# A change to a kernel

A Trainium2 kernel in raw Bass. Each change is traced through the code before it is run; then its result is given, and at the end why.

## The inputs

From the reference program:

~~~python
D_MODEL = 1024
BATCH = 1
SEQ = 256
DEPTH = 2
HEAD_DIM = 64
N_ATTN_HEADS = 8
N_KV_HEADS = 2
GQA_GROUP = N_ATTN_HEADS // N_KV_HEADS
ATTN_WIDTH = N_ATTN_HEADS * HEAD_DIM
KV_WIDTH = N_KV_HEADS * HEAD_DIM
ROPE_DIM = HEAD_DIM // 4
ROPE_THETA = 500000.0
DILATED_PATTERNS = ((128, 1), (512, 4), (2048, 16))
ATTN_BLOCK = 128
SSM_HEAD_DIM = 64
SSM_HEADS = 16
SSM_INNER = SSM_HEADS * SSM_HEAD_DIM
SSM_GROUPS = 2
D_STATE = 128
CONV_WIDTH = 4
CHUNK = 128
CONV_CH = SSM_INNER + 2 * SSM_GROUPS * D_STATE
MIX_WIDTH = ATTN_WIDTH + SSM_INNER
Q_END = ATTN_WIDTH
K_END = Q_END + KV_WIDTH
V_END = K_END + KV_WIDTH
Z_END = V_END + SSM_INNER
XBC_END = Z_END + CONV_CH
IN_PROJ = XBC_END + SSM_HEADS
FFN_HIDDEN = ((8 * D_MODEL + 3 * 256 - 1) // (3 * 256)) * 256
EPS = 1e-5
DEPTH_2 = 4
N_HEADS = D_MODEL // HEAD_DIM
D_FF = 2816
NORM_EPS = 1e-6
N_MIXERS = 3
REL_BUCKETS = 32
REL_MAX_DIST = 1024
QBLK = 128
A_KV_HEADS = 2
A_WINDOW = 128
B_KV_GROUPS = 4
CMP_LEN = 32
def setup_inputs(seed=0):
    out = dict(first_inputs(seed))
    for name, value in second_inputs(seed + 1).items():
        if name != "x":
            out[name + "_2"] = value
    return out
def setup_inputs(seed=0):
    import zlib
    import numpy as np
    out = dict(_drawn_inputs(seed))
    spreads = {}
    factors = {}
    for name, (base, spread) in spreads.items():
        noise = np.random.default_rng([zlib.crc32(name.encode()), seed]).standard_normal(out[name].shape)
        drawn = base * np.exp(spread * noise) if base else spread * noise
        out[name] = __import__('jax').numpy.asarray(drawn.astype(out[name].dtype))
    for name, factor in factors.items():
        out[name] = (out[name] * factor).astype(out[name].dtype)
    return out
~~~

## The kernel

This version passes the check below. Parts that the changes do not touch are left out, as marked.

~~~python
import math
from contextlib import ExitStack
import numpy as np
import concourse.bass as bass
from concourse import mybir
F32 = mybir.dt.float32
F32R = mybir.dt.float32r
I32 = mybir.dt.int32
ALU = mybir.AluOpType
ACT = mybir.ActivationFunctionType
AX_X = mybir.AxisListType.X
P = 128
# ... lines 13 to 98 left out
    def __init__(self, kind, block=0, layer=0, half=0, j=0):
        self.kind, self.block, self.layer, self.half, self.j = kind, block, layer, half, j
def plan_stages():
    st = []
    for l in range(2):
        st.append(Stage("hybrid", layer=l))
# ... lines 105 to 111 left out
KINDS = {
    "hybrid": (14, 20, 4, 4),
    "A": (5, 9, 8, 8),
    "B": (11, 19, 16, 8),
    "C": (12, 16, 8, 8),
}
DUPS = {"hybrid": 2, "A": 2, "B": 8, "C": 0}
# ... lines 119 to 121 left out
OUT_SLOTS = {"hybrid": 6, "A": 4, "B": 4, "C": 4}
def build_block(nc, T, out, stages):
    a = b = units = pairs = proj = gains = dups = outs = pre = post = 0
    for k, s in enumerate(stages):
        s.k = k
        s.a0, s.b0, s.unit0, s.pair0, s.proj0 = a, b, units, pairs, proj
# ... lines 128 to 130 left out
        post += s.kind in ("A", "B", "C") or (s.kind == "ffn" and s.block == 2)
# ... lines 132 to 136 left out
        else:
            n = KINDS[s.kind]
            proj, a, units, pairs = proj + n[0], a + n[1], units + n[2], pairs + n[3]
            gains += s.kind != "hybrid"
# ... lines 141 to 143 left out
    with ctx:
# ... lines 145 to 181 left out
        probs = [ar(at, 768).rearrange("p (h c) -> p h c", h=2) for at in (15360, 16128, 6144)]
# ... lines 183 to 231 left out
        den = sm(8).rearrange("p (b c) -> p b c", b=2)
        rden = sm(8).rearrange("p (b c) -> p b c", b=2)
        esink = sm(8).rearrange("p (b c) -> p b c", b=2)
# ... lines 235 to 267 left out
        score_ready, soft_ready, exp_ready, rden_ready, prob_ready = sem("score_ready"), sem("soft_ready"), sem("exp_ready"), sem("rden_ready"), sem("prob_ready")
# ... lines 269 to 287 left out
        def slot_sources(s, i):
            w_in = {"hybrid": "w_in", "A": "a_w_in_2", "B": "b_w_in_2", "C": "c_w_in_2"}[s.kind]
            w_out = {"hybrid": "w_out", "A": "a_w_out_2", "B": "b_w_out_2", "C": "c_w_out_2"}[s.kind]
            l = s.layer if s.kind == "hybrid" else s.j if s.kind == "A" else 0
            n_proj = KINDS[s.kind][0]
            n_all = KINDS[s.kind][1]
            n_out = OUT_SLOTS[s.kind]
            if i < n_proj:
                c0, width = proj_columns(s, i)
                src = T[w_in][l].rearrange("(k p) n -> p k n", p=P)[:, :, c0:c0 + width]
# ... lines 298 to 305 left out
        def proj_columns(s, i):
            if s.kind == "hybrid":
# ... lines 308 to 310 left out
            if s.kind == "B" and i == 10:
                return 2560, 48
            if s.kind == "B" and i < 6:
                return 256 * (4, 5, 0, 1, 2, 3)[i], 256
            if s.kind == "A":
# ... lines 316 to 319 left out
        def slot_words(s, i):
            return proj_columns(s, i)[1] if i < KINDS[s.kind][0] else 256
        def a_view(buf, n):
            return buf[:, n % 2, :].rearrange("p (k n) -> p k n", k=8)
        def stage_slot(n):
            for s in stages:
                if s.kind != "final" and s.a0 <= n < s.a0 + (FT if s.kind == "ffn" else KINDS[s.kind][1]):
                    return s, n - s.a0
            return None, 0
        def hi_slot_a(act, n, width=256, par=None):
            par = n % 2 if par is None else par
# ... lines 331 to 339 left out
        def lo_slot_a(dve, n, width=256, par=None):
            par = n % 2 if par is None else par
# ... lines 342 to 353 left out
        def ahead_a(split, eng, n):
            s, i = stage_slot(n)
            if s is not None:
# ... lines 357 to 385 left out
        def pre_col(s):
            if s.kind == "hybrid":
# ... lines 388 to 393 left out
        def eps_of(s):
            return EPS1 if s.kind == "hybrid" or (s.kind == "ffn" and s.block == 1) or s.kind == "final" else EPS2
# ... lines 396 to 415 left out
        def pre_act(act, s):
# ... lines 417 to 427 left out
            if s.k and stages[s.k - 1].kind in ("A", "C"):
# ... lines 429 to 438 left out
        def pre_dve(dve, s):
# ... lines 440 to 447 left out
            if s.kind == "B":
# ... lines 449 to 460 left out
        def added_norm(s):
            return not (s.kind == "hybrid" or (s.kind == "ffn" and s.block == 1))
        def wait_out(eng, s, t, c):
# ... lines 464 to 467 left out
            else:
                eng.wait_ge(a_used, s.a0 + KINDS[s.kind][1])
# ... lines 470 to 479 left out
        def post_dve(dve, s):
            def half(v, t, c):
                return v[:, t, c * 512:(c + 1) * 512]
            if not added_norm(s):
                for t in range(NT):
                    for c in range(2):
                        wait_out(dve, s, t, c)
                        if s.kind == "ffn":
                            ins = nc.vector.scalar_tensor_tensor(half(x, t, c), acc[:, 2 * t + c, :], rstdx[:, t:t + 1], half(x, t, c),
                                                                 ALU.mult, ALU.add)
                        else:
                            ins = nc.vector.tensor_tensor(half(x, t, c), acc[:, 2 * t + c, :], half(x, t, c), ALU.add)
# ... lines 492 to 495 left out
            for t in range(NT):
# ... lines 497 to 502 left out
                for c in range(2):
                    nc.vector.scalar_tensor_tensor(half(x, t, c), half(xn, t, c), rstdy[:, t:t + 1], half(x, t, c),
                                                   ALU.mult, ALU.add).then_inc(x_ready[t], 1)
# ... lines 506 to 538 left out
        def down_pe(lhs_hi, lhs_lo, w_hi, w_lo, start, stop):
            for t in range(NT):
                for c in range(2):
                    for i, (l, w) in enumerate(((lhs_hi, w_hi), (lhs_hi, w_lo), (lhs_lo, w_hi))):
# ... lines 543 to 564 left out
        def ffn_last_pe(pe, s):
            def bank_pe(pm, t, c, stop):
                w = slice(c * 512, (c + 1) * 512)
                for i, (l, r) in enumerate(((h_hi, hi_b), (h_hi, lo_b), (h_lo, hi_b))):
# ... lines 569 to 659 left out
        def mixer_sync(sp, s):
            if s.kind == "B":
# ... lines 662 to 665 left out
            for i in range(KINDS[s.kind][1]):
# ... lines 667 to 671 left out
            if s.kind != "hybrid":
                load_gain(sp, s, post_gain(s))
        def proj_modes(s):
            return {"hybrid": [{"q": "f", "kv": "m", "xbc": "f"}.get(kind, "t") for kind, _ in HY_SLOTS], "A": "fmfff",
                    "B": "ffff" + "ff" + "f" + "t" + "f" + "t" + "t", "C": "fft" * 4}[s.kind]
        def proj_pe(pe, s, i):
# ... lines 678 to 693 left out
            for job in jobs:
                o0, c0, w = job[1:4]
                for kt in range(KT):
                    wh, wl = w_hi[:, kt, c0:c0 + w], w_lo[:, kt, c0:c0 + w]
# ... lines 698 to 720 left out
        def by_token(out, bank, func=ACT.Copy, factor=None):
            for t in range(NT):
                ins = nc.scalar.activation(out[:, t, :], bank[:, t, :], func, scale=(rstdx if factor is None else factor)[:, t:t + 1])
            return ins
        def out_pe(pe, s, slots):
            n_out = OUT_SLOTS[s.kind]
            first = s.a0 + KINDS[s.kind][1] - n_out
            for r in slots:
                n = first + r
                if s.kind == "hybrid" and r >= 2:
# ... lines 731 to 742 left out
        def last_out_pe(s, n, r):
            for t in range(NT):
                for c in range(2):
                    for e in range(2):
# ... lines 747 to 750 left out
                        for i, (l, w) in enumerate(((l_hi, w_hi), (l_hi, w_lo), (l_lo, w_hi))):
# ... lines 752 to 755 left out
        def out_split(split, eng, s, slots=None):
            n_out = OUT_SLOTS[s.kind]
            first = s.a0 + KINDS[s.kind][1] - n_out
            for r in slots or range(0 if s.kind == "hybrid" else 2, n_out):
                if split is lo_slot_a and r == n_out - 1:
                    continue
                ahead_a(split, eng, first + r + 2)
        def unit(s, w):
            if s.kind == "hybrid":
                g = 2 * w // (H1 // KV1)
                return w, 0, kT1[:, g, :], (v1, g * HD, g * HD), C("dilated").unsqueeze(1).broadcast_to([P, 2, 384])
            if s.kind == "A":
                g = 2 * w // 8
                return w, 0, kT2[:, g, :], (v2, g * HD, g * HD), bias[:, 2 * w:2 * w + 2, :]
            if s.kind == "B":
# ... lines 771 to 774 left out
        def branches(s):
            return 2 if s.kind == "B" else 1
        def n_units(s):
            return KINDS[s.kind][2]
        def scores_pe(pe, s, w):
            g = s.unit0 + w
            u, _, kt, _, _ = unit(s, w)
            q = qT1 if s.kind == "hybrid" else qT2
            if g >= 2:
                pe.wait_ge(soft_ready, g - 1)
            for hh in range(2):
                r = slice(64 * hh, 64 * hh + 64)
                bank = acc[:, 2 * (g % 2) + hh, :]
# ... lines 788 to 790 left out
        def turn_probs_pe(pe, s, w):
            g = s.unit0 + w
            pe.wait_ge(prob_ready, g + 1)
            if g >= 1:
                pe.wait_ge(pt_act, g)
            for hh in range(2):
                for t in range(NT):
                    mm = nc.tensor.transpose(gu[:, 0, hh * 256 + t * P:hh * 256 + (t + 1) * P],
                                             probs[g % 3][:, hh, t * P:(t + 1) * P], ident)
            mm.then_inc(pt_ready, 1)
            if split_units(s, w) > 1:
                pe.wait_ge(pt_dve, split_units(s, w) - 1)
            for hh in range(2):
                mm = nc.tensor.transpose(gu[:, 1, hh * P:(hh + 1) * P], probs[g % 3][:, hh, 256:384], ident)
            mm.then_inc(pt_ready, 1)
        def values_pe(pe, s, w):
            g = s.unit0 + w
            u, br, _, (v, c0, c1), _ = unit(s, w)
# ... lines 809 to 811 left out
            pe.wait_ge(pt_dve, split_units(s, w))
            if br == 0 and o >= 2:
                pe.wait_ge(o_lo, o - 1)
            for hh, c in ((0, c0), (1, c1)):
                r = slice(64 * hh, 64 * hh + 64)
                bank = tp[r, o % 2, :]
                last = br == nb - 1
                cmp_too = s.kind == "B" and last
                nc.tensor.matmul(bank[:, 0:256], v[:, 0, c:c + HD], probT[:, g % 2, hh * 256:(hh + 1) * 256],
                                 start=(br == 0), stop=False)
                mm = nc.tensor.matmul(bank[:, 128:256], v[:, 1, c:c + HD], probT[:, g % 2, 512 + hh * P:512 + (hh + 1) * P],
                                      start=False, stop=(last and not cmp_too))
                if cmp_too:
                    head = 2 * u + hh
# ... lines 826 to 831 left out
        def first_scores_pe(pe, s):
            last = KINDS[s.kind][0] - (s.kind != "B")
# ... lines 834 to 838 left out
        def attention_pe(pe, s):
            W = n_units(s)
            for k in attention_steps(s):
# ... lines 842 to 845 left out
                if k == 1:
                    if s.kind == "hybrid":
# ... lines 848 to 850 left out
                if k in (W, W + 1) and s.kind != "hybrid":
                    pe.wait_ge(soft_ready, s.unit0 + W)
                    out_pe(pe, s, (k - W,))
                if k == 0:
                    proj_done(pe, s.proj0 + KINDS[s.kind][0] - 2)
                    proj_done(pe, s.proj0 + KINDS[s.kind][0] - 1)
                if 0 <= k - 2 < W:
                    values_pe(pe, s, k - 2)
        def attention_act(act, s, steps):
            W, nb = n_units(s), branches(s)
            for k in steps:
                if 0 <= k - 2 < W:
                    g = s.unit0 + k - 2
                    act.wait_ge(pt_ready, 2 * split_units(s, k - 2) - 1)
                    nc.scalar.activation(probT[:, g % 2, 0:512], gu[:, 0, :], ACT.Copy).then_inc(pt_act, 1)
                if k < W:
                    g = s.unit0 + k
                    b, prob = g % 2, probs[g % 3]
                    act.wait_ge(soft_ready, g + 1)
                    for hh in range(2):
                        nc.scalar.activation(prob[:, hh, 0:128], prob[:, hh, 0:128], ACT.Exp,
                                             bias=nmax[:, b, 2 * hh:2 * hh + 1], accum_out=den[:, b, 2 * hh:2 * hh + 1])
                        ins = nc.scalar.activation(prob[:, hh, 128:384], prob[:, hh, 128:384], ACT.Exp,
                                                   bias=nmax[:, b, 2 * hh + 1:2 * hh + 2], accum_out=den[:, b, 2 * hh + 1:2 * hh + 2])
                    if s.kind == "A":
                        ins = nc.scalar.activation(esink[:, b, :], sarg[:, b, :], ACT.Exp)
                    ins.then_inc(exp_ready, 1)
                if k > W and s.kind != "hybrid":
                    out_split(hi_slot_a, act, s, (k - W - 1,))
                if 0 <= k - 2 < W and (k - 2) % nb == nb - 1:
                    u = (k - 2) // nb
                    o = s.pair0 + u
                    act.wait_ge(o_ready, o + 1)
                    nc.scalar.activation(oT_hi[:, u, :], tp[:, o % 2, 0:256], ACT.Copy).then_inc(o_hi, 1)
        def soft_dve(dve, s, k):
            g = s.unit0 + k
            b, prob = g % 2, probs[g % 3]
            dve.wait_ge(score_ready, g + 1)
            nc.vector.scalar_tensor_tensor(prob, acc[:, 2 * b:2 * b + 2, 0:384], HD ** -0.5, unit(s, k)[4],
                                           ALU.mult, ALU.add)
            dve.drain()
            soft_max_dve(dve, s, k)
        def soft_max_dve(dve, s, k):
            g = s.unit0 + k
            b, prob = g % 2, probs[g % 3]
            if s.kind == "A":
                nc.vector.tensor_tensor(prob[:, :, 128:256], prob[:, :, 128:256],
                                        C("window").unsqueeze(1).broadcast_to([P, 2, P]), ALU.add)
                dve.drain()
            n4 = nmax[:, b, :].rearrange("p (h t) -> p h t", h=2)
            for t, (c0, c1) in enumerate(((0, 128), (128, 384))):
                ins = nc.vector.tensor_reduce(n4[:, :, t:t + 1], prob[:, :, c0:c1], AX_X, ALU.max, negate=True)
            if s.kind == "A":
                dve.drain()
                sk = sinks[:, s.j, 2 * k:2 * k + 2].unsqueeze(2).broadcast_to([P, 2, 2])
                nk = nsinks[:, s.j, 2 * k:2 * k + 2].unsqueeze(2).broadcast_to([P, 2, 2])
                nc.vector.tensor_tensor(n4, n4, nk, ALU.min)
                dve.drain()
                ins = nc.vector.tensor_tensor(sarg[:, b, :].rearrange("p (h t) -> p h t", h=2), n4, sk, ALU.add)
            ins.then_inc(soft_ready, 1)
        def rden_dve(dve, s, w):
            g = s.unit0 + w
            b = g % 2
            dve.wait_ge(exp_ready, g + 1)
            if s.kind == "A":
                nc.vector.tensor_tensor(den[:, b, :], den[:, b, :], esink[:, b, :], ALU.add)
                dve.drain()
            ins = nc.vector.reciprocal(rden[:, b, :], den[:, b, :])
            if s.kind == "B":
                dve.drain()
                r4 = rden[:, b, :].rearrange("p (h t) -> p h t", h=2)
                u, br = w // 2, w % 2
                gt = gates.rearrange("p t (h c) -> p h t c", c=3)[:, 2 * u:2 * u + 2, :, 1 + br]
                ins = nc.vector.tensor_tensor(r4, r4, gt, ALU.mult)
            ins.then_inc(rden_ready, 1)
        def normalise_pool(pool, s):
            for w in range(n_units(s)):
                g = s.unit0 + w
                pool.wait_ge(rden_ready, g + 1)
                prob, r4 = probs[g % 3], rden[:, g % 2, :].rearrange("p (h t) -> p h t", h=2)
                for t, (c0, c1) in enumerate(((0, 128), (128, 384))):
                    ins = nc.gpsimd.tensor_tensor(prob[:, :, c0:c1], prob[:, :, c0:c1],
                                                  r4[:, :, t:t + 1].broadcast_to([P, 2, c1 - c0]), ALU.mult)
                ins.then_inc(prob_ready, 1)
        def attention_dve(dve, s, steps):
            W, nb = n_units(s), branches(s)
            for k in steps:
                if k == 1:
                    rden_dve(dve, s, 0)
                if k < W:
                    soft_dve(dve, s, k)
                if 0 <= k - 2 < W:
                    g = s.unit0 + k - 2
                    dve.wait_ge(pt_ready, 2 * split_units(s, k - 2))
                    nc.vector.tensor_copy(probT[:, g % 2, 512:768], gu[:, 1, 0:256]).then_inc(pt_dve, 1)
                if 0 <= k - 3 < W and (k - 3) % nb == nb - 1:
                    u = (k - 3) // nb
                    o = s.pair0 + u
                    dve.wait_ge(o_hi, o + 1)
                    nc.vector.tensor_tensor(oT_lo[:, u, :], tp[:, o % 2, 0:256], oT_hi[:, u, :].bitcast(F32),
                                            ALU.subtract).then_inc(o_lo, 1)
                if 1 <= k - 1 < W:
                    rden_dve(dve, s, k - 1)
                if k > W and s.kind != "hybrid":
                    out_split(lo_slot_a, dve, s, (k - W - 1,))
        def dup_keys(act, kt, tiles):
            for c in tiles:
                src, dst = (slice(0, 64), slice(64, 128)) if c % 2 == 0 else (slice(64, 128), slice(0, 64))
                act.dma_start(kt[dst, c, :], kt[src, c, :]).then_inc(k_dup, 16)
        def half_keys(kt, c, bank):
            low, high = slice(0, 64), slice(64, 128)
            nc.vector.tensor_tensor(kt[low, c, :], bank[low, 0:256], rb[low, :], ALU.mult)
            return nc.vector.tensor_tensor(kt[high, c + 1, :], bank[high, 0:256], rb[high, :], ALU.mult)
        def evac_A(i):
            c = max(i - 1, 0)
            def q(bank):
                return scaled(qT2[:, 2 * c:2 * c + 2, :], bank)
            def kv(bank):
                half_keys(kT2, 0, bank)
                return token_values(v2[:, :, 0:128], bank)
            return kv if i == 1 else q
        def token_values(v, bank):
            for t in range(NT):
                ins = nc.vector.tensor_scalar(v[:, t, :], bank[:, 256 + t * P:256 + (t + 1) * P], rstdx[:, t:t + 1], None, ALU.mult)
            return ins
        def evac_C(i):
            r = i // 3
            def qk(bank):
                return scaled((qT2, kT2)[i % 3][:, 2 * r:2 * r + 2, :], bank)
            def v(bank):
                return by_token(v2[:, :, 256 * r:256 * r + 256], bank.rearrange("p (t d) -> p t d", t=2))
            return v if i % 3 == 2 else qk
        def scored(s, p):
            w = p - 5 if s.kind == "A" else 2 * (p // 6) + p % 2 if p % 6 > 3 else -1
            return w if 0 <= w < n_units(s) else None
        def unit_slots(s, w):
            r = w // 2
            if s.kind == "A":
                return ((r + 1 if r else 0), 1), 1
            return (3 * r, 3 * r + 1), 3 * r + 2
        turn_flat = tp[:, :, :].rearrange("p b c -> p (b c)")[:, 0:768]
        def score_banks(s, w):
            late = s.kind == "A" and w >= 5
            return (gu[:, 0, :], gu[:, 1, :]) if late else (acc[:, 2 * (w % 2), :], acc[:, 2 * (w % 2) + 1, :])
        def woven_units(s, w):
            return sum(n_units(r) for r in stages[:s.k] if r.kind in ("A", "C")) + w + 1
        def split_units(s, w):
            return sum(n_units(r) for r in stages[:s.k] if r.kind in ("hybrid", "B")) + w + 1
        def last_early(s):
            return 4 if s.kind == "A" else n_units(s) - 1
        def woven_scores_pe(pe, s, w):
            g = s.unit0 + w
            u, _, kt, _, _ = unit(s, w)
            for i in unit_slots(s, w)[0]:
                proj_done(pe, s.proj0 + i)
            if s.kind == "A" and w == 0:
                pe.wait_ge(k_dup, 16 * (s.dup0 + DUPS[s.kind]))
            if w > last_early(s):
                proj_done(pe, s.proj0 + KINDS[s.kind][0] - 2)
                proj_done(pe, s.proj0 + KINDS[s.kind][0] - 1)
# ... lines 1011 to 1013 left out
            for hh in range(2):
                r = slice(64 * hh, 64 * hh + 64)
                bank = score_banks(s, w)[hh]
# ... lines 1017 to 1019 left out
        def woven_turn_pe(pe, s, w):
            g = s.unit0 + w
            pe.wait_ge(prob_ready, g + 1)
# ... lines 1023 to 1026 left out
            for hh in range(2):
                for t in range(NT):
                    nc.tensor.transpose(tp[:, 0, hh * 256 + t * P:hh * 256 + (t + 1) * P],
                                        probs[g % 3][:, hh, t * P:(t + 1) * P], ident)
            for hh in range(2):
                mm = nc.tensor.transpose(tp[:, 1, hh * P:(hh + 1) * P], probs[g % 3][:, hh, 256:384], ident)
            mm.then_inc(pt_whole, 1)
        def woven_values_pe(pe, s, w):
            g = s.unit0 + w
            _, _, _, (v, c0, c1), _ = unit(s, w)
            proj_done(pe, s.proj0 + unit_slots(s, w)[1])
            pe.wait_ge(pt_act, g + 1)
            for hh, c in ((0, c0), (1, c1)):
                bank = tp[slice(64 * hh, 64 * hh + 64), 1, :]
                nc.tensor.matmul(bank[:, 256:512], v[:, 0, c:c + HD], probT[:, g % 2, hh * 256:(hh + 1) * 256],
                                 start=True, stop=False)
                mm = nc.tensor.matmul(bank[:, 384:512], v[:, 1, c:c + HD], probT[:, g % 2, 512 + hh * P:512 + (hh + 1) * P],
                                      start=False, stop=True)
            mm.then_inc(o_ready, 1)
        def middle_pe(pe, s, p):
            if scored(s, p - 3) is not None:
                woven_values_pe(pe, s, scored(s, p - 3))
            if scored(s, p) is not None:
                woven_scores_pe(pe, s, scored(s, p))
        def end_pe(pe, s, p):
            if scored(s, p - 2) is not None:
                woven_turn_pe(pe, s, scored(s, p - 2))
# ... lines 1054 to 1078 left out
        def woven_out_pe(pe, s, r):
            i = KINDS[s.kind][0] + r
# ... lines 1081 to 1083 left out
            if r == 0:
                pe.wait_ge(soft_ready, s.unit0 + last_early(s) + 1)
# ... lines 1086 to 1092 left out
                        l_hi, l_lo = oT_hi[:, k, t * P:(t + 1) * P], oT_lo[:, k, t * P:(t + 1) * P]
                        w_hi, w_lo = hi_a[:, n % 2, w], lo_a[:, n % 2, w]
                        nc.tensor.matmul(acc[:, 2 * t + c, :], l_hi, w_hi, start=(k == 0), stop=False)
                        nc.tensor.matmul(acc[:, 2 * t + c, :], l_hi, w_lo, start=False, stop=False)
                        mm = nc.tensor.matmul(acc[:, 2 * t + c, :], l_lo, w_hi, start=False, stop=False)
                if e == 1:
                    mm.then_inc(a_used, 1)
                end_pe(pe, s, 2 * i + e)
        def ac_pe(pe, s):
            pre_pe(pe, s)
            n_proj = KINDS[s.kind][0]
            for i in range(n_proj):
                if i < 2:
                    proj_pe(pe, s, i)
                else:
                    woven_proj_pe(pe, s, i)
            for r in range(3):
                woven_out_pe(pe, s, r)
            out_pe(pe, s, (3,))
        def tokens_first(s, i):
            return proj_modes(s)[i] == "t"
        def ac_act(act, s):
            evac = evac_A if s.kind == "A" else evac_C
            n_proj, n_all = KINDS[s.kind][0], KINDS[s.kind][1]
            pre_act(act, s)
            rows_act(act, s)
            for i in range(1, n_all):
                for h in range(2):
                    p = 2 * i + h
                    if scored(s, p - 3) is not None:
                        turned_act(act, s, scored(s, p - 3))
                    if h == 0 and i <= n_proj and tokens_first(s, i - 1):
                        evacuate(act, s, i - 1, evac(i - 1))
                    if s.kind == "A" and p == 4:
                        proj_done(act, s.proj0 + 1)
                        dup_keys(act, kT2, (0, 1))
                    if scored(s, p - 1) is not None:
                        exp_act(act, s, scored(s, p - 1))
                    if scored(s, p - 3) is not None:
                        values_act(act, s, scored(s, p - 3))
                    if h == 0:
                        ahead_a(hi_slot_a, act, s.a0 + i + 1)
            post_act(act, s)
        def turned_act(act, s, w):
            g = s.unit0 + w
            act.wait_ge(pt_whole, woven_units(s, w))
            nc.scalar.activation(probT[:, g % 2, :], turn_flat, ACT.Copy).then_inc(pt_act, 1)
        def values_act(act, s, w):
            act.wait_ge(o_ready, s.pair0 + w + 1)
            nc.scalar.activation(oT_hi[:, w, :], tp[:, 1, 256:512], ACT.Copy).then_inc(o_hi, 1)
        def exp_act(act, s, w):
            g = s.unit0 + w
            b, prob = g % 2, probs[g % 3]
            act.wait_ge(soft_ready, g + 1)
            for hh in range(2):
                nc.scalar.activation(prob[:, hh, 0:128], prob[:, hh, 0:128], ACT.Exp,
                                     bias=nmax[:, b, 2 * hh:2 * hh + 1], accum_out=den[:, b, 2 * hh:2 * hh + 1])
                ins = nc.scalar.activation(prob[:, hh, 128:384], prob[:, hh, 128:384], ACT.Exp,
                                           bias=nmax[:, b, 2 * hh + 1:2 * hh + 2], accum_out=den[:, b, 2 * hh + 1:2 * hh + 2])
            if s.kind == "A":
                ins = nc.scalar.activation(esink[:, b, :], sarg[:, b, :], ACT.Exp)
            ins.then_inc(exp_ready, 1)
        def ahead_act(act, s, i):
            act.wait_ge(a_used, s.a0 + i + 1)
            ahead_a(hi_slot_a, act, s.a0 + i + 2)
        def ac_dve(dve, s):
            evac = evac_A if s.kind == "A" else evac_C
            n_proj, n_all = KINDS[s.kind][0], KINDS[s.kind][1]
            pre_dve(dve, s)
            dve.wait_ge(rb_ready, s.pre + 1)
            for i in range(1, n_all):
                for h in range(2):
                    p = 2 * i + h
                    if h == 0 and i <= n_proj and not tokens_first(s, i - 1):
                        evacuate(dve, s, i - 1, evac(i - 1))
# ... lines 1168 to 1181 stand in the diff
                                    ALU.subtract).then_inc(o_lo, 1)
        def woven_soft_dve(dve, s, w):
            g = s.unit0 + w
            b, prob = g % 2, probs[g % 3]
            late = s.kind == "A" and w > last_early(s)
            scores = gu[:, :, 0:384] if late else acc[:, 2 * (w % 2):2 * (w % 2) + 2, 0:384]
            dve.wait_ge(score_ready, g + 1)
            nc.vector.scalar_tensor_tensor(prob, scores, HD ** -0.5, unit(s, w)[4], ALU.mult, ALU.add)
            dve.drain()
            soft_max_dve(dve, s, w)
        def evac_B(i):
            def q(bank):
                return scaled(qT2[:, 2 * i - 4:2 * i - 2, :], bank)
            def c(bank):
                return scaled(craw[:, i, :, :], bank)
            def k(bank):
                br = (i - 6) // 2
                half_keys(kT2, 4 * br, bank[:, 0:256])
                return half_keys(kT2, 4 * br + 2, bank[:, 256:512])
            def v(bank):
                br = (i - 7) // 2
                return by_token(v2b[:, :, 256 * br:256 * br + 256], bank.rearrange("p (t d) -> p t d", t=2))
            def g(bank):
                return by_token(gexp.rearrange("p (t c) -> p t c", t=2), bank.rearrange("p (t d) -> p t d", t=2)[:, :, 0:48],
                                ACT.Exp, nrstdx)
            return c if i < 2 else q if i < 6 else g if i == 10 else (k, v)[i % 2]
        def shift_rows(act, m):
            for g in range(BG):
                src = craw[64 * (g % 2):64 * (g % 2) + 64, m, g // 2, :]
                act.dma_start(zsh[0:64, g, 0:256], src).then_inc(zsh_full, 16)
                act.dma_start(zsh[64:128, g, 0:255], src[:, 1:256]).then_inc(zsh_full, 16)
        def b_pe(pe, s):
            pre_pe(pe, s)
            for i in range(11):
                proj_pe(pe, s, i)
            proj_done(pe, s.proj0 + 10)
            for m in range(2):
                pe.wait_ge(z_lo, m + 1)
                for q in range(2):
                    n = s.a0 + 11 + 2 * m + q
                    pe.wait_ge(a_lo, n + 1)
                    for kk in range(8):
                        j = 8 * q + kk
                        c = slice(64 * (j % 4), 64 * (j % 4) + 64)
                        xh, xl = oT_hi[:, 4 * m + j // 4, c], oT_lo[:, 4 * m + j // 4, c]
                        wh, wl = a_view(hi_a, n)[:, kk, :], a_view(lo_a, n)[:, kk, :]
                        for l, w in ((xh, wh), (xh, wl), (xl, wh)):
                            mm = nc.tensor.matmul(tp[0:64, m, 0:256], l, w, start=(j == 0 and l is xh and w is wh),
                                                  stop=(j == CJ - 1 and l is xl))
                    mm.then_inc(a_used, 1)
            for m in range(2):
                pe.wait_ge(cmp_hid, m + 1)
                for e in range(2):
                    mm = nc.tensor.transpose(acc[:, m, 64 * e:64 * e + 64], hidt[0:64, m, e * P:(e + 1) * P], ident[0:64, 0:64])
                mm.then_inc(hid_turned, 1)
            pe.wait_ge(w2_full, 64)
            pe.wait_ge(hid_out, 1)
            for e in range(2):
                mm = nc.tensor.matmul(gu[:, 0, 0:64], w2dup[:, 0, e, :], hid2[:, 64 * e:64 * e + 64],
                                      start=(e == 0), stop=(e == 1))
            mm.then_inc(cmp_kv, 1)
            pe.wait_ge(hid_rep, 1)
            hr = hidr.rearrange("p (e g c) -> p e g c", e=2, g=BG)
            for g in range(BG):
                for e in range(2):
                    mm = nc.tensor.matmul(gu[:, 1, g * HD:(g + 1) * HD], hr[:, e, g, :], w2dup[:, 1, e, 0:HD],
                                          start=(e == 0), stop=(e == 1))
            mm.then_inc(cmp_kv, 1)
            pe.wait_ge(ckv_out, 2)
            for t in range(NT):
                for u in range(8):
                    c = 256 * t + 32 * u
                    mm = nc.tensor.matmul(gu[:, 0, c:c + 32], qT2[:, u, t * P:(t + 1) * P], kcd[:, u // 2, :, :],
                                          start=True, stop=True)
# ... lines 1256 to 1314 left out
        def b_dve(dve, s):
# ... lines 1316 to 1319 left out
            for i in range(11):
# ... lines 1321 to 1323 left out
                if i in (2, 4):
# ... lines 1325 to 1327 left out
                    for g in range(BG):
                        src = zsh[:, g, :].rearrange("p (n c) -> p c n", c=CMP_STRIDE)
                        for half in range(2):
                            pos = cols[:, 1, 48 + 16 * m + 8 * half:48 + 16 * m + 8 * half + 8].unsqueeze(2).broadcast_to([P, 8, 16])
                            ins = nc.vector.tensor_tensor(z4[:, 8 * half:8 * half + 8, g, :], src[:, 0:16:2, half:half + 16],
                                                          pos, ALU.add)
# ... lines 1334 to 1345 left out
            nc.vector.tensor_scalar(gexp, gexp, 1.0, None, ALU.add)
            dve.drain()
            nc.vector.reciprocal(gates, gexp.rearrange("p (t c) -> p t c", t=2))
# ... lines 1349 to 1359 left out
            for t in range(NT):
                nc.vector.scalar_tensor_tensor(p4[:, t, :, 0:16], gu[:, 0, 256 * t:256 * t + 256].rearrange("p (h c) -> p h c", h=NH),
                                               HD ** -0.5, C("cmpbias")[:, 16 * t:16 * t + 16].unsqueeze(1).broadcast_to([P, NH, 16]),
                                               ALU.mult, ALU.add)
# ... lines 1364 to 1376 left out
            for t in range(NT):
                nc.vector.tensor_reduce(dn[:, t, :].unsqueeze(2), p4[:, t, :, 0:16], AX_X, ALU.add)
# ... lines 1379 to 1381 left out
            nc.vector.reciprocal(cden, cden)
# ... lines 1383 to 1528 left out
        def hybrid_dve(dve, s):
# ... lines 1530 to 1533 left out
            def rope(r):
# ... lines 1535 to 1542 left out
                if r:
                    ins = nc.vector.tensor_tensor(raw, t1, t2, ALU.add)
                else:
                    nc.vector.tensor_tensor(kT1[0:64, 0, :], t1[0:64, 0, :], t2[0:64, 0, :], ALU.add)
                    ins = nc.vector.tensor_tensor(kT1[64:128, 1, :], t1[64:128, 0, :], t2[64:128, 0, :], ALU.add)
# ... lines 1548 to 1556 left out
            def taps(i):
                dve.wait_ge(tap3, 6 * L + i + 1)
                for tap in range(3):
                    for e in range(2):
                        k = 2 * i + e
                        ins = nc.vector.scalar_tensor_tensor(conv[:, k, :], upad[:, k, tap:tap + 256],
                                                             col(0, 4 * CT * L + CT * tap + k), conv[:, k, :],
                                                             ALU.mult, ALU.add)
# ... lines 1565 to 1569 left out
            def softplus():
                proj_done(dve, s.proj0 + HY_SLOTS.index(("dt", 0)))
                nc.vector.tensor_tensor(th(dt_x), th(dt_raw), dtb[:, L, :].unsqueeze(1).broadcast_to([P, 2, 16]), ALU.add)
# ... lines 1573 to 1577 left out
                nc.vector.tensor_scalar(dt_w, dt_u, 1.0, None, ALU.add).then_inc(dt_one, 1)
                dve.drain()
                nc.vector.tensor_scalar(dt_e, dt_w, 1.0, None, ALU.is_equal)
                nc.vector.tensor_scalar(dt_d, dt_w, -1.0, None, ALU.add)
                dve.drain()
                nc.vector.tensor_tensor(dt_d, dt_d, dt_e, ALU.add)
                dve.drain()
                nc.vector.reciprocal(dt_d, dt_d)
                dve.wait_ge(dt_log, L + 1)
                nc.vector.tensor_tensor(dt_e, dt_e, dt_ln, ALU.add)
# ... lines 1588 to 1592 left out
                nc.vector.scalar_tensor_tensor(dt, dt_x, 0.0, dt_e, ALU.max, ALU.add)
# ... lines 1594 to 1625 left out
            for c in range(NT):
                for q4 in range(4):
                    dve.wait_ge(row_ps, 8 * L + 4 * c + q4 + 1)
                    for e in range(4):
                        h = 4 * q4 + e
                        ins = nc.vector.scalar_tensor_tensor(mTs[c][:, h, :], acc[:, q4, e * P:(e + 1) * P],
                                                             cs[:, 16 * c + h:16 * c + h + 1], C("negtri"),
                                                             ALU.subtract, ALU.add)
# ... lines 1634 to 1642 left out
            for c in range(NT):
# ... lines 1644 to 1646 left out
                nc.vector.tensor_tensor(y[:, c, :], banks[:, :, :].rearrange("p g n -> p (g n)"), y[:, c, :], ALU.add)
                if c == 1:
# ... lines 1649 to 1652 left out
                    nc.vector.tensor_tensor(y[:, 1, :], y[:, 1, :], xs[:, 1, :], ALU.add)
# ... lines 1654 to 1664 left out
        def rsqrt_pool(pool, rs, at, ss, eps, more=0.0):
            n = rs.shape[1]
            nc.gpsimd.tensor_scalar(ms[:, at:at + n], ss, eps, more, ALU.add, ALU.add)
            pool.drain()
            return nc.gpsimd.tensor_tensor(rs, ms[:, at:at + n], mhalf[:, 0:n], ALU.pow)
        def pre_pool(pool, s):
# ... lines 1671 to 1673 left out
            if s.kind == "ffn" and added_norm(s):
                nc.gpsimd.tensor_scalar(eps_y, ssx, 4 * EPS2, 4 * EPS2 * EPS2, ALU.mult, ALU.add)
# ... lines 1676 to 1696 left out
        def final_pe(pe, s):
# ... lines 1698 to 1700 left out
            for b, bank in enumerate(flip_banks()):
                nc.tensor.matmul(bank, C("flip"), bias_rev[:, 2 * b:2 * b + 2, :], start=True, stop=True).then_inc(flip_ready, 1)
        def flip_out(copy, b):
            bank = flip_banks()[b].rearrange("p (h c) -> p h c", h=2)
            for c0, src in ((0, P), (P, 0), (2 * P, P)):
                ins = copy(bias[:, 2 * b:2 * b + 2, c0:c0 + P], bank[:, :, src:src + P])
# ... lines 1707 to 1735 left out
            yield rows[32:48, 1, :], T["ssm_norm"].rearrange("l (k c) -> (l k) c", c=P)
            yield rows[48:80, 1, :], T["b_cmp_pos_2"][0].rearrange("m (j l) d -> (m j) (l d)", l=2)
            for i in range(2):
                yield rows[0:96, 2 + i, :], T["norm_g_2"][2 * i:2 * i + 2].rearrange("l g (k c) -> (l g k) c", c=P)
            yield posb.bitcast(I32), T["positions"][0].partition_broadcast(P)
            for dst, name in ((dtb, "dt_bias"), (alog, "a_log"), (dskip, "d_skip"), (sinks, "a_sinks_2")):
                yield dst, T[name].partition_broadcast(P)
            yield rtab[0:NBUCKET, :], T["rel_bias_2"]
        LOADS = 17
        ROWS = (120, 80, 96, 96)
        def setup_pe(pe):
            pe.wait_ge(loaded, 16 * LOADS)
            for k, r in enumerate(ROWS):
                mm = nc.tensor.transpose(tp[:, 0, k * P:k * P + r], rows[0:r, k, :], ident[0:r, 0:r])
            mm.then_inc(cols_ps, 1)
            nc.tensor.matmul(tp[0:NH, 1, 0:384], rtab[0:NBUCKET, :], C("bucket", NBUCKET), start=True, stop=True).then_inc(rows_ps, 1)
        def setup_dve_(dve):
            nc.vector.memset(mhalf, -0.5)
            nc.vector.memset(ones, 1.0)
            dve.wait_ge(loaded, 16 * LOADS)
            posf, ang = setup_t[:, 0, :], setup_t[:, 1, :]
            nc.vector.tensor_copy(posf, posb.bitcast(I32))
            dve.drain()
            nc.vector.tensor_scalar(ang, posf, C("invf"), None, ALU.mult)
            dve.drain()
            two_pi = (6.28125, 0.0019340515136719, 1.2556659146e-6)
            nc.vector.tensor_scalar(setup_t[:, 3, :], ang, math.pi / 2, None, ALU.add)
            nc.vector.tensor_copy(setup_t[:, 2, :], ang)
            dve.drain()
            arg, turns_ = setup_t[:, 2:4, :], setup_t[:, 4:6, :]
            magic = 1.5 * 2.0 ** 23
            nc.vector.tensor_scalar(turns_, arg, 1.0 / (2 * math.pi), magic, ALU.mult, ALU.add)
            dve.drain()
            nc.vector.tensor_scalar(turns_, turns_, magic, None, ALU.subtract)
            dve.drain()
            for part in two_pi:
                nc.vector.scalar_tensor_tensor(arg, turns_, -part, arg, ALU.mult, ALU.add)
                dve.drain()
            nc.vector.tensor_scalar(arg, arg, 3.1415925, -3.1415925, ALU.min, ALU.max).then_inc(angles, 1)
            dve.wait_ge(cols_ps, 1)
            for k, r in enumerate(ROWS):
                nc.vector.tensor_copy(cols[:, k, 0:r], tp[:, 0, k * P:k * P + r])
            nc.vector.tensor_scalar(nsinks, sinks, -1.0, None, ALU.mult).then_inc(setup_dve, 1)
            dve.wait_ge(rows_ps, 1)
            nc.vector.tensor_tensor(bias_row[0:NH, :], tp[0:NH, 1, 0:384], C("future", NH), ALU.add).then_inc(bias_row_ready, 1)
            lo_slot_a(dve, 0)
        def setup_act_(act):
            act.wait_ge(loaded, 16 * LOADS)
            nc.scalar.activation(apos, alog, ACT.Exp)
            act.wait_ge(angles, 1)
            nc.scalar.activation(sin, setup_t[:, 2, :], ACT.Sin)
            nc.scalar.activation(cos, setup_t[:, 3, :], ACT.Sin).then_inc(setup_act, 1)
            for n in range(2):
                hi_slot_a(act, n)
        block = ctx.enter_context(nc.Block())
        @block.sync
        def _(sp):
            for dst, src in setup_loads():
                sp.dma_start(dst, src).then_inc(loaded, 16)
            for s in stages:
                {"ffn": ffn_sync, "final": final_sync}.get(s.kind, mixer_sync)(sp, s)
            for t in range(NT):
                sp.wait_ge(x_ready[t], 2 * len(stages))
            sp.dma_start(out[0].rearrange("(t p) d -> p t d", p=P), x[:, :, :]).then_inc(stored, 16)
            sp.wait_ge(stored, 16)
        @block.gpsimd
        def _(pool):
            if any(s.kind == "final" for s in stages):
                pool.wait_ge(bias_row_ready, 1)
                pool.dma_start(scratch, bias_row[0:NH, :]).then_inc(scratch_out, 16)
                pool.wait_ge(scratch_out, 16)
            for s in stages:
                if s.kind == "final":
                    pool.wait_ge(final_sq, 2)
# ... lines 1810 to 1816 stand in the diff
                    for c in range(NT):
                        pool.wait_ge(ssm_sq, 2 * s.layer + c + 1)
                        o = slice(4 + 2 * c, 6 + 2 * c)
                        nc.gpsimd.tensor_scalar(ms[:, o], ssg[:, 2 * c:2 * c + 2], float(SSM_GROUPS) / SSM_INNER, EPS1, ALU.mult, ALU.add)
                        pool.drain()
                        nc.gpsimd.tensor_tensor(rstd[:, o], ms[:, o], mhalf[:, 0:2], ALU.pow).then_inc(rstd_ready, 1)
                if added_norm(s):
                    post_pool(pool, s)
        @block.scalar
        def _(act):
            setup_act_(act)
            for s in stages:
                {"ffn": ffn_act, "final": final_act, "hybrid": hybrid_act, "B": b_act}.get(s.kind, ac_act)(act, s)
        @block.vector
        def _(dve):
            setup_dve_(dve)
            for s in stages:
                {"ffn": ffn_dve, "final": final_dve, "hybrid": hybrid_dve, "B": b_dve}.get(s.kind, ac_dve)(dve, s)
        @block.tensor
        def _(pe):
            setup_pe(pe)
            for s in stages:
                {"ffn": ffn_pe, "final": final_pe, "hybrid": hybrid_pe, "B": b_pe}.get(s.kind, ac_pe)(pe, s)
NAMES = ("x", "positions", "norm_mix", "w_in", "conv_w", "conv_b", "dt_bias", "a_log", "d_skip", "ssm_norm", "w_out",
         "norm_ffn", "w_gate", "w_up", "w_down", "final_norm", "rel_bias_2", "norm_g_2", "ffn_w_in_2", "ffn_w_out_2",
         "a_w_in_2", "a_w_out_2", "a_sinks_2", "b_w_in_2", "b_w_out_2", "b_cmp_pos_2", "b_cmp_w1_2", "b_cmp_w2_2",
         "c_w_in_2", "c_w_out_2")
def kernel(**inputs):
    import concourse.bacc as bacc
    from concourse.bass_utils import run_bass_kernel_spmd
    nc = bacc.Bacc("TRN2", target_bir_lowering=False, num_devices=1)
    arrays = {f"in_{n}": np.ascontiguousarray(inputs[n]) for n in NAMES}
    arrays["in_constants"] = constants()
    T = {n[3:]: nc.dram_tensor(n, a.shape, mybir.dt.from_np(a.dtype), kind="ExternalInput").ap() for n, a in arrays.items()}
    out = nc.dram_tensor("out", (1, SEQ, D), F32, kind="ExternalOutput").ap()
    build_block(nc, T, out, plan_stages())
    return run_bass_kernel_spmd(nc, [arrays], core_ids=[0]).results[0]["out"]
~~~

## The check

Each version is built for the chip and then run in the instruction-level simulator with its race detector on. The run must end, and the outputs must be finite and agree with the reference within bounds. A version can fail by a data race, a semaphore race, a deadlock, NaN or inf, wrong values, a read of memory that it has not written, or a refusal by the build. The simulator fills memory that was never written with NaN and refuses most reads of bytes that still belong to an earlier tile. The race detector takes semaphore waits and drains, with what follows from them, as order. Queue order serves between TensorE's matmuls and transposes, except in the row-tile case below; on another engine it does not order a compute instruction's write after an earlier compute instruction's read, whatever the distance. It also counts as data races, when nothing orders them, two engines on one PSUM bank and 32-partition quadrant, reads included; two matmuls from different row tiles of one tiling mode into one bank and quadrant; and two Pool instructions in which different Q7 cores both read or both write the same 16 partitions, the cores being counted from each operand's start partition. A wait on an engine's compute instruction covers its earlier compute instructions. Most reads of SBUF or PSUM bytes last written under another tensor's name are refused, padding included.

## Change 1, to the kernel above

~~~diff
--- before.py
+++ after.py
@@ -1168,14 +1168,26 @@
                     if h == 1:
                         ahead_a(lo_slot_a, dve, s.a0 + i + 1)
                     if scored(s, p - 1) is not None:
-                        if scored(s, p - 3) is not None:
-                            dve.wait_ge(prob_ready, s.unit0 + scored(s, p - 3) + 1)
-                        rden_dve(dve, s, scored(s, p - 1))
+                        normalise_dve(dve, s, scored(s, p - 1))
                     if scored(s, p - 3) is not None:
                         values_dve(dve, s, scored(s, p - 3))
                     if scored(s, p) is not None:
                         woven_soft_dve(dve, s, scored(s, p))
             post_dve(dve, s)
+        def normalise_dve(dve, s, w):
+            g = s.unit0 + w
+            b, prob = g % 2, probs[g % 3]
+            dve.wait_ge(exp_ready, g + 1)
+            if s.kind == "A":
+                nc.vector.tensor_tensor(den[:, b, :], den[:, b, :], esink[:, b, :], ALU.add)
+                dve.drain()
+            nc.vector.reciprocal(rden[:, b, :], den[:, b, :])
+            dve.drain()
+            for hh in range(2):
+                for t, (c0, c1) in enumerate(((0, 128), (128, 384))):
+                    ins = nc.vector.tensor_scalar(prob[:, hh, c0:c1], prob[:, hh, c0:c1], rden[:, b, 2 * hh + t:2 * hh + t + 1],
+                                                  None, ALU.mult)
+            ins.then_inc(prob_ready, 1)
         def values_dve(dve, s, w):
             dve.wait_ge(o_hi, s.pair0 + w + 1)
             nc.vector.tensor_tensor(oT_lo[:, w, :], tp[:, 1, 256:512], oT_hi[:, w, :].bitcast(F32),
@@ -1810,7 +1822,7 @@
                     rsqrt_pool(pool, rstdy, 0, ssx, EPS1).then_inc(rstdf_ready, 1)
                     continue
                 pre_pool(pool, s)
-                if s.kind in KINDS:
+                if s.kind in ("hybrid", "B"):
                     normalise_pool(pool, s)
                 if s.kind == "hybrid":
                     skip_pool(pool, s)
~~~

### Trace

1. Hunks in order.
 - Hunk 1, in `ac_dve` (A and C stages): drops `dve.wait_ge(prob_ready, ...)` for the unit two positions earlier, and replaces `rden_dve` by `normalise_dve`.
 - Same hunk, new `normalise_dve`: waits on `exp_ready`; adds `esink` to `den` for A; writes `rden[:, b, :]`; scales four slices of `probs[g % 3]` in place; increments `prob_ready` once. It does not name `rden_ready`.
 - Hunk 2, in the Pool block: `normalise_pool` runs only for `"hybrid"` and `"B"`, instead of every kind in `KINDS`.
 - Touched: `den`, `rden`, three `probs` buffers, and semaphores `exp_ready`, `prob_ready`, `rden_ready`. No PSUM and no new space.

2. Operands of `normalise_dve`. `tensor_scalar` takes `prob[:, hh, 0:128]` or `[:, hh, 128:384]`, with a `[P, 1]` scalar `rden[:, b, 2*hh+t : +1]`. Index `2*hh+t` runs 0 to 3 in a 4-column row. The exponentials put their sums in `den[:, b, 2*hh]` and `2*hh+1`, so the halves match. The Trainium skill's Vector engine page allows a `[P, 1]` scalar read per partition. All operands are fp32 in SBUF, start at partition 0, and input and output coincide exactly. Legal, with right values.

3. Same-engine ordering inside it. Is `rden` read before the reciprocal lands? `nc.vector.reciprocal(...)` is followed by `dve.drain()`, and the same page says a same-engine read after write needs more than the automatic flush, so this explicit drain matters. For A, the `den` sum is also drained before the reciprocal. The exponentials and their accumulators are covered by `exp_ready >= g + 1`. The read-after-write suspicion closes on these drains.

4. The removed wait: what did it protect? It kept the reciprocal from overwriting `rden[:, g % 2]` while Pool still read it for unit g-2. In A and C no Pool reader remains. The reader is now DVE itself: unit g-2's four scalings precede at least unit g-1's drains, in `woven_soft_dve` or in `normalise_dve`, before unit g writes the same `rden` half. In A, unit 0 at p=6, unit 1 at p=7 and unit 2 at p=8 each carry a drain after their reciprocal. The last units 6 and 7, at p=12 and 13, have the drain of `normalise_dve(6)` between unit 5 and unit 7. Ordered.

5. Reuse of `probs`. Unit w+3 rewrites unit w's buffer in `woven_soft_dve`. In A unit w is scored at p=w+5, so unit 3 comes at p=8, after `values_dve(0)` at p=8, which waits `o_hi`. That follows PE's values, which follow the transposes through ACT's `pt_act`. In C, unit 0 is at p=4 and unit 3 at p=11; `values_dve(0)` is at p=7. DVE's own earlier scaling of that buffer has drains in between. PE's `woven_turn_pe` waits `prob_ready >= g + 1`, and the increment sits on the last of the four scalings, which covers the earlier ones. ACT's later writes to `den` wait for `soft_ready` of unit g+2, issued by DVE after unit g's reads. Closed.

6. Count of `prob_ready`. Two hybrids of 4 units give 8 from Pool. An A stage adds 8 from DVE with `unit0 = 8`, one per unit, reaching 16. The waits `g + 1` keep matching the running unit number, so this semaphore carries on across engines.

7. Count of `rden_ready`. Who increments it now? The printed increment is in `rden_dve`: `ins.then_inc(rden_ready, 1)`. After the change `rden_dve` is called only from `attention_dve`, the path of the split-turn stages, as `split_units` sums `("hybrid", "B")`. So hybrid and B units increment it; A and C units do not. Who waits? `normalise_pool`: `pool.wait_ge(rden_ready, g + 1)` with `g = s.unit0 + w`. And `unit0` comes from `build_block`, `units + n[2]`, for every kind in `KINDS`, A and C included. So does the threshold run ahead of the count in a B stage that follows an A stage?

8. Stage order. The body that appends A, B and C is left out. The printed facts point to A before B: hybrids are appended first, `DEPTH_2 = 4` with `N_MIXERS = 3`, kinds are listed A, B, C, only A has an index `s.j` into stacked weights and sinks, and the weights of B and C are taken at index 0. Four layers cycling through three mixers give A, B, C, A. The `final` stage flips out the `bias` that A uses, so it precedes A. With that order B has `unit0 = 4 + 4 + 8 = 16`.

9. Run B by hand. On entry `rden_ready` = 8 and `prob_ready` = 16. Pool, w=0: waits `rden_ready >= 17`. DVE in `attention_dve`: at k=0 `soft_dve(0)`; at k=1 `rden_dve(0)` raises `rden_ready` to 9, then `soft_dve(1)`; at k=2 `soft_dve(2)`, then `dve.wait_ge(pt_ready, 2 * split_units(s, 0))`, that is 2 * (8 + 1) = 18. Even `rden_dve(1)` stands after that wait. PE's `turn_probs_pe` for unit 0 waits `prob_ready >= 17`, and only Pool's `normalise_pool` gives that in B. Pool needs 17, DVE has given 9 and is stopped for PE, PE is stopped for Pool. A cycle.

10. Could another count close it? Before the change A's `rden_dve` calls gave 8 increments, so the count at B entry was 16 and unit 0 made 17, which matches exactly. The diff adds no replacement and leaves the threshold alone. Even all 16 units of B would give only 24 against the last threshold of 32. The suspicion is confirmed.

11. Anything earlier? The hybrids run through unchanged code with `unit0` 0 and 4. Stage A is ordered by steps 3 to 6. Pool now reaches A's `post_pool` sooner; its waits lie in left-out lines. DVE's `prob_ready` increments in A follow Pool's hybrid ones, since DVE waited on `pt_ready` after PE consumed them.

12. Weighing: the missing `rden_ready` increments of A stop stage B on every schedule, given the order A, B, C, A. No race or wrong value is found before it. The forecast is a hang in B's attention at k=2, with Pool on `rden_ready`, PE on `prob_ready` and DVE on `pt_ready`. What doubt remains lies in the unprinted stage order.

Verdict before the run: it deadlocks (chance of passing: 4 in 100).

### Result

The version deadlocked.

~~~text
DeadlockException: Deadlock detected!
simulate(): machine quiescent with 32 timeline(s) still parked — deadlock:
  core 0 I-1239: parked on SemWait { wait: SyncWait { sync_type: semaphore, id: 151, ant_name: Some("rden_ready"), wait_mode: sem_ge_imm, wait_value: Some(17), wait_reg: None }, receive_overhead_ns: 35 }
  core 0 I-12943: parked on SemWait { wait: SyncWait { sync_type: semaphore, id: 152, ant_name: Some("prob_ready"), wait_mode: sem_ge_imm, wait_value: Some(17), wait_reg: None }, receive_overhead_ns: 12 }
  core 0 I-2936: parked on SemWait { wait: SyncWait { sync_type: semaphore, id: 153, ant_name: Some("pt_ready"), wait_mode: sem_ge_imm, wait_value: Some(17), wait_reg: None }, receive_overhead_ns: 8 }
[cut]
~~~

## Trying a fix

Steps 7 and 9 found this: Pool is parked on `rden_ready` 17 and PE on `prob_ready` 17. The third printed line, `pt_ready` 17, is the Activation engine's odd threshold in `attention_act`; DVE's 18 is not in the printed part, and the message is cut.

~~~diff
--- before.py
+++ after.py
@@ -927,5 +927,5 @@
             for w in range(n_units(s)):
                 g = s.unit0 + w
-                pool.wait_ge(rden_ready, g + 1)
+                pool.wait_ge(rden_ready, split_units(s, w))
                 prob, r4 = probs[g % 3], rden[:, g % 2, :].rearrange("p (h t) -> p h t", h=2)
                 for t, (c0, c1) in enumerate(((0, 128), (128, 384))):
~~~

`split_units(s, w)` counts hybrid and B units only, as `rden_ready` now does: 1 to 8 in the hybrids, 9 to 24 in B. Pool can then raise `prob_ready` to 17, whose running count stays whole. The remaining risk is that stage B, C or the second A hides another fault, or that Pool's earlier arrival at `post_pool` meets a left-out line. Both look unlikely. Chance of passing: 90 in 100.

The patched version passed the check.

The run confirms that the count mends the hang and that no fault behind it fails the check; the patched version was not run on a chip. The patch cures the fault: the threshold now counts the units that raise `rden_ready`. It adds no order and gives up no part of the change. Another place would be `normalise_dve`, raising `rden_ready` once per unit so that the running unit number holds again; that version was not run.

## Why change 1 failed

The deciding rule is that a wait's threshold must not exceed the sum of the increments, earlier ones included, that can be issued before the wait passes; it follows from the code. Before the change `rden_dve` ran for A and C units too, so `g + 1` matched the count. A chip would hang as well (not run): the Trainium skill's page on debugging hangs names an unsatisfiable semaphore wait as a cause of hangs.

The trace in hindsight. Steps 7 and 9 decided it, and step 10's 24 against 32 holds. Step 8 inferred the stage order from printed facts, as the lines that set it are left out. The failing run settles that 8 woven units precede B, since 17 is 16 + 1 and `pt_ready` 17 means only the hybrids' 8 among split units; it does not show whether the stage is A or C, nor the order after B. Step 2's fp32 rested on left-out allocation lines. Steps 9 and 12 put DVE's stop at `pt_ready`; the printed part of the message shows only ACT there, and the order of scores and transposes in `attention_pe` is left out, so DVE may already stop at `score_ready` of unit 2, which is also before `rden_dve` of unit 1. Step 11 left A's `post_pool` waits open; the patched version meets no fault there in the check.

To carry over. When some stages stop incrementing a semaphore that runs across all stages, recompute the threshold of each remaining wait on it, above all in a later stage that still uses the old path and counts units with a global index.
